# A change to a kernel

A Trainium2 kernel in raw Bass. Each change is traced through the code before it is run; then its result is given, and at the end why.

## The inputs

From the reference program:

~~~python
D_MODEL = 1024
BATCH = 1
SEQ = 1024
DEPTH = 2
DEC_BATCH = 1
DEC_SEQ = 256
PAST_LEN = 128
GRID_W = 64
HD = 64
H_A = 4
Q_LORA = 256
KV_LORA = 128
NOPE_A = 64
ROPE_A = 32
V_A = 64
H_B = 4
DIL_PATTERNS = ((128, 1), (512, 4), (2048, 16))
N_BUCKETS = 32
MAX_DISTANCE = 1024
H_C = 8
KV_C = 2
D_MIX = H_A * V_A + H_B * HD + H_C * HD
IN_SIZES = (Q_LORA, KV_LORA, ROPE_A, H_B * HD, H_B * HD, H_B * HD, H_C * HD, KV_C * HD, KV_C * HD)
N_IN = sum(IN_SIZES)
D_FF = 2816
CONV_W = 3
Q_BLOCK = 128
ROPE_THETA = 10000.0
EPS = 1e-6
kernel_name = 'hybrid_parallel_encoder'
_drawn_inputs = setup_inputs
def setup_inputs(seed: int = 0) -> dict:
    key = jax.random.key(seed)
    ks = jax.random.split(key, 20)
    f32 = jnp.float32
    def nrm(k, shape, scale):
        return jax.random.normal(k, shape, f32) * scale
    def gain(k, shape):
        return 1.0 + 0.05 * jax.random.normal(k, shape, f32)
    return {
        'x_prompt': nrm(ks[0], (BATCH, SEQ, D_MODEL), 1.0),
        'x_sample': nrm(ks[1], (DEC_BATCH, DEC_SEQ, D_MODEL), 1.0),
        'rel_bias': nrm(ks[2], (N_BUCKETS, H_B), 0.5),
        'norm_mix_pre': gain(ks[3], (DEPTH, D_MODEL)),
        'norm_mix_post': gain(ks[4], (DEPTH, D_MODEL)),
        'w_in': nrm(ks[5], (DEPTH, D_MODEL, N_IN), D_MODEL ** -0.5),
        'q_lora_norm': gain(ks[6], (DEPTH, Q_LORA)),
        'w_uq': nrm(ks[7], (DEPTH, Q_LORA, H_A * (NOPE_A + ROPE_A)), Q_LORA ** -0.5),
        'kv_norm': gain(ks[8], (DEPTH, KV_LORA)),
        'w_ukv': nrm(ks[9], (DEPTH, KV_LORA, H_A * (NOPE_A + V_A)), KV_LORA ** -0.5),
        'c_q_norm': gain(ks[10], (DEPTH, HD)),
        'c_k_norm': gain(ks[11], (DEPTH, HD)),
        'w_out': nrm(ks[12], (DEPTH, D_MIX, D_MODEL), D_MIX ** -0.5),
        'norm_ffn_pre': gain(ks[13], (DEPTH, D_MODEL)),
        'norm_ffn_post': gain(ks[14], (DEPTH, D_MODEL)),
        'w_up': nrm(ks[15], (DEPTH, D_MODEL, 2 * D_FF), D_MODEL ** -0.5),
        'conv_w': nrm(ks[16], (DEPTH, CONV_W, 2 * D_FF), CONV_W ** -0.5),
        'conv_b': nrm(ks[17], (DEPTH, 2 * D_FF), 0.01),
        'w_down': nrm(ks[18], (DEPTH, D_FF, D_MODEL), D_FF ** -0.5),
    }
def setup_inputs(seed=0):
    import zlib
    import numpy as np
    out = dict(_drawn_inputs(seed))
    spreads = {}
    factors = {'conv_b': 4.592}
    for name, (base, spread) in spreads.items():
        noise = np.random.default_rng([zlib.crc32(name.encode()), seed]).standard_normal(out[name].shape)
        drawn = base * np.exp(spread * noise) if base else spread * noise
        out[name] = __import__('jax').numpy.asarray(drawn.astype(out[name].dtype))
    for name, factor in factors.items():
        out[name] = (out[name] * factor).astype(out[name].dtype)
    return out
~~~

## The kernel

This version passes the check below. Parts that the changes do not touch are left out, as marked.

~~~python
import math
from contextlib import ExitStack
import numpy as np
import concourse.bass as bass
from concourse import mybir
from concourse.alu_op_type import AluOpType as ALU
F32 = mybir.dt.float32
F32R = mybir.dt.float32r
ACT = mybir.ActivationFunctionType
AX = mybir.AxisListType
P = 128
D = 1024
# ... lines 13 to 16 left out
KC = D // P
NT = T // P
H_A, H_B, H_C = 4, 4, 8
HEADS = H_A + H_B + H_C
# ... lines 21 to 28 left out
LOG_SET = "natural_log_exp_and_others"
# ... lines 30 to 35 left out
G_MIX_PRE, G_MIX_POST, G_FFN_PRE, G_FFN_POST, G_QL, G_KV, G_CQ, G_CK, N_GAINS = 0, 8, 16, 24, 32, 34, 35, 36, 37
N_PARAMS = N_GAINS + 4 * (2 * D_FF // P)
class Ctx:
    pass
def place_buffers(nc, c):
    at = [(nc.sbuf_base + 31) // 32 * 32]
    def take(name, shape, dt=F32):
        t = nc.alloc_sbuf_tensor_at(name, shape, dt, offset=at[0])
        at[0] += 4 * int(np.prod(shape[1:]))
        at[0] = (at[0] + 31) // 32 * 32
        return t
# ... lines 47 to 59 left out
    c.hh = take("hh", [P, KC, T], F32R)
    c.hl = take("hl", [P, KC, T], F32R)
    raw_at = at[0]
    c.raw = [take(f"raw{i}", [P, KC, P]) for i in range(2)]
    wh_at = at[0]
    c.wh = [take(f"wh{i}", [P, KC, P], F32R) for i in range(2)]
    c.wl = [take(f"wl{i}", [P, KC, P], F32R) for i in range(2)]
# ... lines 67 to 77 left out
    at[0] = after_y
# ... lines 79 to 82 left out
    at[0] = cb_at + 4 * 4 * KC * P
# ... lines 84 to 92 left out
    at[0] = arena
# ... lines 94 to 99 left out
    after_common = at[0]
# ... lines 101 to 105 left out
    assert at[0] <= end
    at[0] = after_common
    c.rot = [take(f"rot{i}", [P, T]) for i in range(2)]
    c.st2 = [take(f"st2_{i}", [P, T]) for i in range(2)]
    projections_end = at[0]
    at[0] = raw_at
    q1_1, q2_1 = take("q1_1", [P, T], F32R), take("q2_1", [P, T], F32R)
    assert at[0] >= wh_at
# ... lines 114 to 116 left out
    assert at[0] <= arena
    at[0] = arena
# ... lines 119 to 124 stand in the diff
    c.vl = [take(f"vl{i}", [P, NT, VL_COLS], F32R) for i in range(2)]
    at[0] = max(at[0], projections_end)
# ... lines 127 to 131 left out
    c.mx = take("mx", [P, 8, 2])
    c.m = take("m", [P, 3 * ROW_PITCH])
# ... lines 134 to 142 stand in the diff
    chunk = 4 * T
    c.x_all = nc.alloc_sbuf_tensor_at("x_all", [P, KC, T], F32, offset=h_at + KC * chunk)
    c.out_tok = [nc.alloc_sbuf_tensor_at(f"out_tok{t}", [P, D], F32, offset=h_at + 4 * D * t) for t in range(NT)]
    c.squares = nc.alloc_sbuf_tensor_at("squares", [P, KC, T], F32, offset=h_at)
    at[0] = cb_at
    c.acc_final = [take(f"acc_final{i}", [P, 512]) for i in range(2)]
    c.end_squares = [take(f"end_squares{i}", [P, 512]) for i in range(6)]
    at[0] = cb_at
# ... lines 151 to 153 left out
    assert at[0] <= end, (at[0], end)
# ... lines 155 to 158 left out
def bank(c, b, w=512, rows=slice(0, P), off=0):
    return c.ps[rows, b * 512 + off:b * 512 + off + w]
def end_phase(nc, sems):
    nums = [s.num for s in sems]
    nc.multi_engine_barrier(list(nc.engines), sems_to_clear=range(min(nums), max(nums) + 1))
def product(pe, out, pairs, after_chunk=None):
    for k, (wh, wl, xh, xl) in enumerate(pairs):
        pe.matmul(out, wh, xh, start=(k == 0), stop=False)
        pe.matmul(out, wh, xl, start=False, stop=False)
        last = pe.matmul(out, wl, xh, start=False, stop=(k == len(pairs) - 1))
        if after_chunk and k < len(pairs) - 1:
            after_chunk(k)
    return last
# ... lines 172 to 185 left out
def take_input(nc, c):
# ... lines 187 to 200 left out
    ssq, log, root = (c.row_stats[:, NT * i:NT * (i + 1)] for i in range(3))
# ... lines 202 to 205 left out
    with ExitStack() as ex:
        def sem(name):
            return ex.enter_context(nc.semaphore(name))
# ... lines 209 to 211 left out
        raw_arrived = [sem("raw_arrived0"), sem("raw_arrived1")]
        stored, line_stored = sem("stored"), sem("line_stored")
        squared, logged, rooted, scaled = sem("squared"), sem("logged"), sem("rooted"), sem("scaled")
# ... lines 215 to 221 left out
        w_hi, w_lo, unit_done = sem("w_hi"), sem("w_lo"), sem("unit_done")
        products, added, rows_turned, params, const = sem("products"), sem("added"), sem("rows_turned"), sem("params"), sem("const")
        with nc.Block() as block:
# ... lines 225 to 369 left out
            def _(act):
# ... lines 371 to 392 left out
                def split(n, tile):
                    act.wait_ge(raw_arrived[n % 2], 16 * (n // 2 + 1))
                    act.activation(tile[:], c.raw[n % 2][:], ACT.Copy).then_inc(w_hi, 1)
# ... lines 396 to 410 left out
            def _(dve):
# ... lines 412 to 421 left out
                def scale(t):
# ... lines 423 to 427 left out
                    dve.scalar_tensor_tensor(out=tok, in0=tok, scalar=root[:, t:t + 1], in1=c.gain_cast[:],
                                             op0=ALU.mult, op1=ALU.mult).then_inc(scaled, 1)
                def low(t):
                    for g in range(2):
                        dve.wait_ge(hi_done, 2 * t + g + 1)
                        dve.tensor_tensor(part(c.hl, t, g), turn_bank(SCALED, t, g).rearrange("p (k t) -> p k t", k=4),
                                          part(c.hh, t, g).bitcast(F32), ALU.subtract).then_inc(lo_done, 1)
# ... lines 435 to 471 left out
            def _(pool):
                for i in range(4):
                    hi, lo = (c.next_hi[i], c.next_lo[i]) if i < 2 else (c.wh[i - 2], c.wl[i - 2])
                    pool.wait_ge(w_hi, i + 1)
                    pool.tensor_tensor(lo[:], c.raw[i % 2][:], hi[:].bitcast(F32), ALU.subtract).then_inc(w_lo, 1)
        end_phase(nc, arrived + [ident_in, gain_in, table_in, flip_in, params_in, tiles_in] + raw_arrived +
                  [stored, line_stored, squared, logged, rooted, scaled, turned, kept_dve, kept_act, gain_turned, gain_copied, hi_done, lo_done, w_hi, w_lo, unit_done,
# ... lines 479 to 485 left out
def w_in_chunk(c, L, col):
    return c.w_in[bass.ds(L, 1), :, col:col + P].rearrange("a (k p) n -> p (a k) n", p=P)
HEAD_UNITS = [(QB, 416), (QB + P, 544), (QC, 1184), (QC + P, 1312), (QC + 2 * P, 1440), (QC + 3 * P, 1568), (KC_ROW, 1696),
              (KB, 672), (KB + P, 800), (VB, 928), (VC, 1824), (VB + P, 1056)]
# ... lines 490 to 495 stand in the diff
    return r * ROW_PITCH + qt - ROW_TILES[r][0]
def head_unit(c, L, n):
    return w_in_chunk(c, L, HEAD_UNITS[n][1])
def out_unit(c, L, n):
    return c.w_out[bass.ds(L, 1), :, n * P:n * P + P].rearrange("a (k p) n -> p (a k) n", p=P)
def up_unit(c, L, i, unit):
    col = (i * 2 + unit // 2) * P + (unit % 2) * D_FF
    return c.w_up[bass.ds(L, 1), :, bass.ds(col, P)].rearrange("a (k p) n -> p (a k) n", p=P)
def load_weights(sp, c, n, dst, src, raw_arrived, w_lo, ready=0):
    if n >= 2 + ready:
        sp.wait_ge(w_lo, n - 1 - ready)
    sp.dma_start(dst, src).then_inc(raw_arrived[n % 2], 16)
def split_hi(act, c, n, raw_arrived, w_used, w_hi, part=lambda t: t[:], arrivals=None, ready=0, done=0):
    if (arrivals or n // 2 + 1) > ready // 2:
        act.wait_ge(raw_arrived[n % 2], 16 * ((arrivals or n // 2 + 1) - ready // 2))
    if n >= 2 + done:
        act.wait_ge(w_used, n - 1 - done)
    act.activation(part(c.wh[n % 2]), part(c.raw[n % 2]), ACT.Copy).then_inc(w_hi, 1)
def split_lo(pool, c, n, w_hi, w_lo, part=lambda t: t[:], ready=0):
    pool.wait_ge(w_hi, n + 1 - ready)
    pool.tensor_tensor(part(c.wl[n % 2]), part(c.raw[n % 2]), part(c.wh[n % 2]).bitcast(F32), ALU.subtract).then_inc(w_lo, 1)
def latent_projections(nc, c, L):
# ... lines 518 to 523 left out
    with ExitStack() as ex:
        def sem(name):
            return ex.enter_context(nc.semaphore(name))
# ... lines 527 to 530 left out
        tables, unit_done, evacuated, squared = sem("tables"), sem("unit_done"), sem("evacuated"), sem("squared")
        aux_done, aux_read_act, aux_read_dve = sem("aux_done"), sem("aux_read_act"), sem("aux_read_dve")
        root, normed, lat_hi, lat_lo = sem("root"), sem("normed"), sem("lat_hi"), sem("lat_lo")
        cos_done, roped = sem("cos_done"), sem("roped")
        stored = [sem(f"stored{i}") for i in range(3)]
        with nc.Block() as block:
            @block.sync
            def _(sp):
# ... lines 539 to 549 left out
                sp.dma_start(c.raw[1][:], head_unit(c, L, 1)).then_inc(head_arrived[1], 16)
                sp.wait_ge(q_lo, 1)
                sp.dma_start(c.raw[0][:], head_unit(c, L, 0)).then_inc(head_arrived[0], 16)
# ... lines 553 to 702 left out
def head_projections(nc, c, L):
# ... lines 704 to 707 left out
    with ExitStack() as ex:
        def sem(name):
            return ex.enter_context(nc.semaphore(name))
        raw_arrived = [sem("raw_arrived0"), sem("raw_arrived1")]
        w_hi, w_lo, w_used = sem("w_hi"), sem("w_lo"), sem("w_used")
        tables, evacuated, squared, unit_sum, turned = sem("tables"), sem("evacuated"), sem("squared"), sem("unit_sum"), [sem("turned0"), sem("turned1")]
        sum_read, turn_read, root, cos_done, added, roped = (sem("sum_read"), sem("turn_read"), sem("root"), sem("cos_done"),
                                                             sem("added"), sem("roped"))
        stored, head0 = [sem(f"stored{i}") for i in range(3)], sem("head0")
        with nc.Block() as block:
# ... lines 718 to 892 left out
            def _(dve):
# ... lines 894 to 906 left out
                def first_values(part):
                    tiles, nt = (slice(0, 8), 8) if part == 0 else (slice(8, 10), 2)
# ... lines 909 to 915 left out
                for n in ROPED:
# ... lines 917 to 924 left out
                    dve.wait_ge(root, 3 * r + 3)
# ... lines 926 to 933 left out
def attention(nc, c, L):
# ... lines 935 to 938 left out
    NS = len(STEPS)
# ... lines 940 to 946 left out
    G_TOTAL = HEADS * NS
# ... lines 948 to 959 left out
    def side_work(h, i):
        work = []
        if 0 < h < HEADS and i < NM - max_lead(h):
            work.append(("max", h, max_lead(h) + i))
        if 0 < h + 1 < HEADS and i >= NS - max_lead(h + 1):
# ... lines 965 to 967 left out
        if i == 7 and 0 < h < HEADS:
            work.append(("row", h, 2))
        if i in (15, 17) and 0 < h + 1 < HEADS:
            work.append(("row", h + 1, (i - 15) // 2))
        return work
    side_order = [item for g in range(G_TOTAL) for item in side_work(*divmod(g, NS))]
    side_bank = {item: SIDE + n % 2 for n, item in enumerate(side_order)}
    def ended(g, lag):
        h, i = divmod(g - lag, NS)
        return [3 * h + LAST.index(i)] if 0 <= h < HEADS and i in LAST else []
# ... lines 978 to 981 left out
    with ExitStack() as ex:
        def sem(name):
            return ex.enter_context(nc.semaphore(name))
        q_raw, k_raw, v_raw, consts, q_hi, k_hi, q_lo, k_lo = c.q_raw, c.k_raw, c.v_raw, c.consts, c.q_hi, c.k_hi, c.q_lo, c.k_lo
# ... lines 986 to 992 stand in the diff
            what, h, j = item
            if what == "max":
                return max_taken, NM * h + j + 1
            if what == "values":
                return v_lo, 2 * (kv_count(h) - 1) + j + 1
            return row_copied, 3 * h + j + 1
        with nc.Block() as block:
            @block.sync
            def _(sp):
                sp.wait_ge(c.heads_stored, 16 * 3)
                for h in range(1, HEADS):
# ... lines 1004 to 1033 left out
                                          ap=[[1, P], [1, GW // 2]])
                            sp.dma_start(c.graw[i][:], src).then_inc(table_raw, 16)
# ... lines 1036 to 1044 stand in the diff
                    h, i = divmod(g, NS)
                    block, q0, w, kt, first, last = STEPS[i]
# ... lines 1047 to 1074 left out
                def values(g):
                    h, i = divmod(g, NS)
                    block, q0, w, kt, first, last = STEPS[i]
                    if first and h >= 1:
                        pe.wait_ge(scaled, 3 * (h - 1) + block + 1)
# ... lines 1080 to 1086 left out
                    pe.matmul(out, c.vh[kv(h)][:, kt, :], c.pl[g % RING][:, 0:w], start=False, stop=last).then_inc(pv_done, 1)
# ... lines 1088 to 1122 left out
                for g in range(G_TOTAL + PV_LAG):
                    if 0 <= g < G_TOTAL:
                        scores(g)
                    for item in side_work(*divmod(g, NS)):
                        if n >= 2:
                            pe.wait_ge(*side_read(side_order[n - 2]))
                        what, h, j = item
                        if what == "max":
                            max_scores(h, j, side_bank[item])
                        elif what == "values":
                            turn_values(h, j, side_bank[item])
                        else:
                            turn_row(h, j, side_bank[item])
# ... lines 1136 to 1144 stand in the diff
                        act.wait_ge(k_raw, 32 * (kv_count(h) - 1))
                    if h == 1 and b == 0:
# ... lines 1147 to 1163 left out
                def denominators(o):
                    q0, w, rows = out_block(o)
                    act.wait_ge(pv_done, o // 3 * NS + LAST[o % 3] + 1)
                    if o >= 1:
                        act.wait_ge(scaled, o)
                    act.activation(c.ln_den[0:64, 0:w], bank(c, OB + o % 3, w, slice(64, P)), ACT.Ln).then_inc(ln_done, 1)
                    act.wait_ge(ln_done, o + 1)
                    act.activation(c.rden[0:64, 0:w], c.ln_den[0:64, 0:w], ACT.Exp, scale=-1.0).then_inc(rden_done, 1)
                for g in range(G_END):
                    h, i = divmod(g, NS)
                    if 0 <= g < G_TOTAL:
# ... lines 1175 to 1177 left out
                        if g >= RING:
                            act.wait_ge(pv_done, g - RING + 1)
# ... lines 1180 to 1191 left out
            def _(pool):
                before = [None, None, 0]
                def settle(rows, semaphore, count):
                    if before[0] is not None and before[0] != rows:
                        pool.wait_ge(before[1], before[2])
                    before[:] = [rows, semaphore, count]
# ... lines 1198 to 1205 left out
                def low_q(h, b):
# ... lines 1207 to 1210 left out
                    pool.tensor_tensor(c.q2[h % 3][0:r, t0:t0 + w], c.rq[0:r, t0:t0 + w], c.q1[h % 3][0:r, t0:t0 + w].bitcast(F32),
                                       ALU.subtract).then_inc(q_lo, 1)
                def lo_k(h, b):
# ... lines 1214 to 1225 left out
                    settle((rows.start, rows.stop), k_lo, n)
                    pool.tensor_tensor(out[rows, t0:t0 + w], c.rk[rows, t0:t0 + w], c.k1[kv(h)][rows, t0:t0 + w].bitcast(F32),
                                       ALU.subtract).then_inc(k_lo, 1)
                def lo_table(h, i):
# ... lines 1230 to 1232 left out
                    settle((0, P), table_lo, n)
                    pool.tensor_tensor(c.gl[h % 2][:, sl], c.graw[i][:], c.gh[h % 2][:, sl].bitcast(F32), ALU.subtract).then_inc(table_lo, 1)
                def split_output(o):
                    q0, w, rows = out_block(o)
                    pool.wait_ge(scaled, o + 1)
                    settle((rows.start, rows.stop), out_lo, o + 1)
                    pool.tensor_copy(c.hh[rows, o // 6, q0:q0 + w], c.ot[o % 2][rows, 0:w]).then_inc(out_hi, 1)
                    pool.wait_ge(out_hi, o + 1)
                    pool.tensor_tensor(c.hl[rows, o // 6, q0:q0 + w], c.ot[o % 2][rows, 0:w], c.hh[rows, o // 6, q0:q0 + w].bitcast(F32),
                                       ALU.subtract).then_inc(out_lo, 1)
                def stationary_constants(slot):
                    if slot == 1:
                        pool.wait_ge(c.heads_stored, 16 * 3)
                    settle((96, 97), consts, 3 * slot + 1)
                    pool.memset(c.k1[slot][96:97, :].bitcast(F32), 1.0).then_inc(consts, 1)
# ... lines 1248 to 1253 stand in the diff
                for g in range(G_END):
                    h, i = divmod(g, NS)
                    if h == 0 and i in (3, 4, 5):
                        low_q(1, i - 3)
                    if i in (9, 11, 13) and h + 2 < HEADS:
                        high_q(h + 2, (i - 9) // 2)
                        low_q(h + 2, (i - 9) // 2)
                    if i < 3 and new_kv(h + 1):
# ... lines 1262 to 1267 stand in the diff
            def _(dve):
                def take_max(h, j, b):
# ... lines 1270 to 1287 left out
                def split_values(h, part, b):
                    n = kv_count(h) - 1
                    tiles, nt = (slice(0, 8), 8) if part == 0 else (slice(8, 10), 2)
                    src = bank(c, b, 64 * nt).rearrange("p (t v) -> p t v", v=64)
                    dve.wait_ge(v_turned, 2 * n + part + 1)
                    if h >= 2:
                        dve.wait_ge(pv_done, NS * (h - 1))
                    dve.tensor_copy(c.vh[kv(h)][:, tiles, 0:64], src).then_inc(v_hi, 1)
                    dve.wait_ge(v_hi, 2 * n + part + 1)
                    dve.tensor_tensor(c.vl[kv(h)][:, tiles, 0:64], src, c.vh[kv(h)][:, tiles, 0:64].bitcast(F32), ALU.subtract).then_inc(v_lo, 1)
                def scale_output(o):
                    q0, w, rows = out_block(o)
                    dve.wait_ge(rden_done, o + 1)
                    if o >= 2:
                        dve.wait_ge(out_lo, o - 1)
                    dve.tensor_tensor(c.ot[o % 2][rows, 0:w], bank(c, OB + o % 3, w, slice(0, 64)), c.rden[0:64, 0:w],
                                      ALU.mult).then_inc(scaled, 1)
                for g in range(G_END):
# ... lines 1306 to 1314 left out
                    if 0 <= g < G_TOTAL:
                        w = STEPS[i][2]
                        dve.wait_ge(exp_done, 2 * g + 2)
                        if g >= RING:
                            dve.wait_ge(pv_done, g - RING + 1)
                        dve.tensor_tensor(c.pl[g % RING][:, 0:w], bank(c, ST + g % 3, w), c.ph[g % RING][:, 0:w].bitcast(F32),
                                          ALU.subtract).then_inc(p_low, 1)
                    for o in ended(g, PV_LAG + 2):
# ... lines 1323 to 1329 stand in the diff
    R1, R2 = 6, 7
    SQUARE_BANKS = ((3, 7), (3, 7), (2, 5))
# ... lines 1332 to 1342 left out
    with ExitStack() as ex:
        def sem(name):
            return ex.enter_context(nc.semaphore(name))
        raw_arrived = [sem("raw_arrived0"), sem("raw_arrived1")]
        w_hi, w_lo, unit_done, evacuated, squared, acc_added = (sem("w_hi"), sem("w_lo"), sem("unit_done"), sem("evacuated"),
                                                                sem("squared"), sem("acc_added"))
        summed, logged, root = sem("summed"), sem("logged"), sem("root")
        x_in = [sem(f"x_in{b}") for b in range(3)]
        scaled, added_pool, added_dve, stored = sem("scaled"), sem("added_pool"), sem("added_dve"), sem("stored")
# ... lines 1352 to 1355 left out
        def wait_added(engine, b, k):
            if k in ADD_ON_DVE:
                engine.wait_ge(added_dve, b * len(ADD_ON_DVE) + before(k, ADD_ON_DVE) + 1)
# ... lines 1359 to 1370 stand in the diff
                    sp.dma_start(x_chunk(b, k), c.s_x[:, k, t0:t0 + w]).then_inc(x_in[b], 16)
                def store(b):
                    t0, w = BLOCKS[b]
# ... lines 1374 to 1380 stand in the diff
                for i in range(2):
                    load_raw(KC + i, up_unit(c, L, 0, i))
# ... lines 1383 to 1395 left out
                    load_x(2, k)
                for i in range(2):
# ... lines 1398 to 1404 stand in the diff
                def products(out, n, b, chunks):
                    t0, w = BLOCKS[b]
                    wh, wl = weight(n)
                    for k in chunks:
                        pe.matmul(out, wh[:, k, :], c.hh[:, k, t0:t0 + w], start=(k == 0), stop=False)
                        pe.matmul(out, wh[:, k, :], c.hl[:, k, t0:t0 + w], start=False, stop=False)
                        last = pe.matmul(out, wl[:, k, :], c.hh[:, k, t0:t0 + w], start=False, stop=(k == KC - 1))
# ... lines 1412 to 1419 stand in the diff
                            pe.wait_ge(squared, x - 3)
                        else:
                            pe.wait_ge(acc_added, (KC - 1) * prev_b + prev_n)
                    products(bank(c, OUT_BANKS[x % 4], BLOCKS[b][1]), n, b, range(KC)).then_inc(unit_done, 1)
                def sums(b):
                    w = BLOCKS[b][1]
                    pe.wait_ge(acc_added, (KC - 1) * (b + 1))
                    if b >= 1:
                        pe.wait_ge(scaled, KC * b)
                    pe.matmul(bank(c, R1, w), c.ones[:], c.m_acc[0][:, 0:w], start=True, stop=True).then_inc(summed, 1)
# ... lines 1430 to 1433 left out
                        pe.wait_ge(normed, KC * b)
                    pe.matmul(bank(c, R2, w), c.ones[:], c.m_acc[1][:, 0:w], start=True, stop=True).then_inc(new_summed, 1)
# ... lines 1436 to 1447 stand in the diff
                    if n == 0:
                        sums(0)
# ... lines 1450 to 1464 left out
                wait_low(pe, lo_pool, lo_dve, 2)
                up(0, 2)
# ... lines 1467 to 1491 stand in the diff
                        dst = c.m_acc[0][:, 0:w]
                    else:
                        act.wait_ge(evacuated, x + 1)
                        dst = bank(c, OUT_BANKS[x % 4], w)
                    act.activation(dst, bank(c, OUT_BANKS[x % 4], w), ACT.Square).then_inc(squared, 1)
                def take(n, b):
                    evacuate(n, b)
                    square(n, b)
                def roots(b):
                    r = bank(c, R1, BLOCKS[b][1])
                    act.wait_ge(summed, b + 1)
                    act.activation(r, r, ACT.Ln, scale=1.0 / D, bias=c.eps[:]).then_inc(logged, 1)
                    act.wait_ge(logged, b + 1)
                    act.activation(r, r, ACT.Exp, scale=-0.5).then_inc(root, 1)
                def new_squares(b, chunks):
                    w = BLOCKS[b][1]
                    for k in chunks:
# ... lines 1509 to 1513 left out
                        elif k == 1 and b == 2:
                            act.wait_ge(acc_added, 3 * (KC - 1))
# ... lines 1516 to 1525 left out
                def high(b, chunks):
                    t0, w = BLOCKS[b]
# ... lines 1528 to 1540 stand in the diff
                for n in range(3, KC):
                    take(n, 0)
# ... lines 1543 to 1568 left out
                split(KC)
                new_squares(1, range(6, KC))
                take(5, 2)
                split(KC + 1)
# ... lines 1573 to 1578 left out
                split(KC + 2)
# ... lines 1580 to 1584 left out
                               bias=c.conv[:, 3, 0:1]).then_inc(centred, 1)
            @block.gpsimd
# ... lines 1587 to 1593 stand in the diff
                    for k in range(KC):
                        if k not in ADD_ON_DVE:
                            pool.wait_ge(scaled, KC * b + k + 1)
                            pool.tensor_tensor(y_chunk(b, k), y_chunk(b, k), x_chunk(b, k), ALU.add).then_inc(added_pool, 1)
                def low(b):
                    t0, w = BLOCKS[b]
                    for k in range(KC):
                        if k not in LOW_ON_DVE:
# ... lines 1602 to 1608 stand in the diff
                add(1)
                low_weight(KC)
# ... lines 1611 to 1616 left out
            def _(dve):
                def add_square(n, b):
                    w = BLOCKS[b][1]
                    acc = c.m_acc[0][:, 0:w]
                    dve.wait_ge(squared, KC * b + n + 1)
                    if n >= 2:
                        dve.wait_ge(acc_added, (KC - 1) * b + n - 1)
                    dve.tensor_tensor(acc, acc, bank(c, OUT_BANKS[(KC * b + n) % 4], w), ALU.add).then_inc(acc_added, 1)
                def first_norm(b, between={}):
                    w = BLOCKS[b][1]
                    dve.wait_ge(root, b + 1)
                    for k in range(KC):
                        y = y_chunk(b, k)
                        dve.scalar_tensor_tensor(out=y, in0=bank(c, R1, w), scalar=c.gain[:, G_MIX_POST + k:G_MIX_POST + k + 1],
                                                 in1=y, op0=ALU.mult, op1=ALU.mult).then_inc(scaled, 1)
                        if k - 1 in ADD_ON_DVE:
                            y = y_chunk(b, k - 1)
                            dve.wait_ge(x_in[b], 16 * KC)
                            dve.wait_ge(scaled, KC * b + k)
# ... lines 1636 to 1646 left out
                def second_norm(b, between={}):
# ... lines 1648 to 1650 left out
                    for k in range(KC):
# ... lines 1652 to 1654 left out
                        if k - 1 in LOW_ON_DVE:
                            dve.wait_ge(hi_done, KC * b + k)
                            dve.tensor_tensor(c.hl[:, k - 1, t0:t0 + w], y_chunk(b, k - 1),
                                              c.hh[:, k - 1, t0:t0 + w].bitcast(F32), ALU.subtract).then_inc(lo_dve, 1)
# ... lines 1659 to 1687 left out
                                             in1=c.cb[0][:, t0 + 1:t0 + s], op0=ALU.mult, op1=ALU.add).then_inc(left, 1)
                dve.wait_ge(left, 2)
# ... lines 1690 to 1696 stand in the diff
    DOWN_BANKS = [3, 4, 5, 6, 7] * 4 + [3, 4, 6, 7]
    TAIL_BANKS = [6, 7, 0, 1, 2, 3, 4, 5] + ([0, 1, 2, 3, 0, 1, 2, 3] + [0, 1, 2, 3, 0, 1, 2, 3] if final else
# ... lines 1699 to 1708 left out
    with ExitStack() as ex:
        def sem(name):
            return ex.enter_context(nc.semaphore(name))
        raw_arrived = [sem("raw_arrived0"), sem("raw_arrived1")]
        w_hi, w_lo, w_used = sem("w_hi"), sem("w_lo"), sem("w_used")
# ... lines 1714 to 1716 left out
        act_lo1, last_done, squared, acc_added = sem("act_lo1"), sem("last_done"), sem("squared"), sem("acc_added")
        summed, logged, root, scaled, added, stored = (sem("summed"), sem("logged"), sem("root"), sem("scaled"), sem("added"),
                                                       sem("stored"))
        x_in = [sem(f"x_in{b}") for b in range(3)]
# ... lines 1721 to 1723 left out
        normed, hi_done, lo_pool, lo_dve, unit_done, params = (sem("normed"), sem("hi_done"), sem("lo_pool"), sem("lo_dve"),
                                                               sem("unit_done"), sem("params"))
# ... lines 1726 to 1739 left out
        def wait_added(engine, b, k):
            if final or b < 2:
                engine.wait_ge(added, KC * b + k + 1)
            elif k in SHORT_ADDS_ON_DVE:
                engine.wait_ge(added_dve, before(k, SHORT_ADDS_ON_DVE) + 1)
            else:
                engine.wait_ge(added, KC * b + k - before(k, SHORT_ADDS_ON_DVE) + 1)
        def end_square(b, k):
            return c.end_squares[3 * (b % 2) + k - ADDED_SQUARES][:, 0:BLOCKS[b][1]]
        def wait_product_read(engine, u):
            b, o = tail_block(u)
            if o == 0 or o >= ADDED_SQUARES:
                engine.wait_ge(down_added, (FF_PAIRS - 1) * 24 + u + 1)
            else:
                engine.wait_ge(acc_added, (ADDED_SQUARES - 1) * b + o)
        def wait_copied(engine, n):
# ... lines 1756 to 1759 left out
        with nc.Block() as block:
# ... lines 1761 to 1804 left out
            def _(pe):
# ... lines 1806 to 1832 left out
                def last_products(u, k):
# ... lines 1834 to 1836 left out
                    wh, wl = c.wh[s][:, o, :], c.wl[s][:, o, :]
# ... lines 1838 to 1878 left out
                def unit(m, b, chunks):
                    t0, w = BLOCKS[b]
                    o, wh, wl = bank(c, 3 * m + b, w), c.next_hi[m], c.next_lo[m]
# ... lines 1882 to 1968 left out
            def split(act, n, slot, parity, raws, wait=True, slot_used=True, units=1):
                if wait:
                    act.wait_ge(raw_arrived[parity], 16 * (raws - 2))
                if slot_used:
                    act.wait_ge(w_used, n - 4)
                act.activation(c.wh[slot][:], c.raw[parity][:], ACT.Copy).then_inc(w_hi, units)
# ... lines 1975 to 2170 left out
            def _(dve):
# ... lines 2172 to 2237 left out
                def second_scale(b, chunks):
                    w = BLOCKS[b][1]
                    at = (L + 1) * N_PARAMS + G_MIX_PRE
# ... lines 2241 to 2335 left out
        end_phase(nc, raw_arrived + [w_hi, w_lo, w_used, centred, shifted, gelu_done, gated, act_hi, act_lo,
                                     down_done, down_added, cleared, left, act_lo1, last_done, squared, acc_added, summed, logged,
                                     root, scaled, added, stored] + x_in + x_out + [turned, copied_act, copied_dve, new_squared, new_part,
                                     new_logged, new_root, normed, hi_done, lo_pool, lo_dve, unit_done, params, added_dve])
def encoder(nc, c):
    c.s_x = nc.dram_tensor("residual", (P, KC, T), F32, kind="Internal").ap()
    c.s_z = nc.dram_tensor("heads", (Z_ROWS, T), F32, kind="Internal").ap()
    c.s_line = nc.dram_tensor("distance_lines", (H_B, N_DIST), F32, kind="Internal").ap()
    place_buffers(nc, c)
    c.latents_stored = nc.alloc_semaphore("latents_stored")
    c.heads_stored = nc.alloc_semaphore("heads_stored")
    c.q_raw = nc.alloc_semaphore("q_raw")
    c.k_raw = nc.alloc_semaphore("k_raw")
    c.v_raw = nc.alloc_semaphore("v_raw")
    c.consts = nc.alloc_semaphore("consts")
    c.q_hi = nc.alloc_semaphore("q_hi")
    c.k_hi = nc.alloc_semaphore("k_hi")
    c.q_lo = nc.alloc_semaphore("q_lo")
    c.k_lo = nc.alloc_semaphore("k_lo")
    c.v_turned = nc.alloc_semaphore("v_turned")
    c.v_hi = nc.alloc_semaphore("v_hi")
    c.v_lo = nc.alloc_semaphore("v_lo")
    c.max_scored = nc.alloc_semaphore("max_scored")
    c.max_taken = nc.alloc_semaphore("max_taken")
    c.max_ready = nc.alloc_semaphore("max_ready")
# ... lines 2361 to 2366 stand in the diff
        head_projections(nc, c, L)
        attention(nc, c, L)
        project_and_normalise(nc, c, L)
        gated_mlp(nc, c, L, L == DEPTH - 1)
# ... lines 2371 to 2433 left out
~~~

## The check

Each version is built for the chip and then run in the instruction-level simulator with its race detector on. The run must end, and the outputs must be finite and agree with the reference within bounds. A version can fail by a data race, a semaphore race, a deadlock, NaN or inf, wrong values, a read of memory that it has not written, or a refusal by the build. The simulator fills memory that was never written with NaN and refuses most reads of bytes that still belong to an earlier tile.

## Change 1, to the kernel above

~~~diff
--- before.py
+++ after.py
@@ -119,6 +119,7 @@
     k1_1, k2_1, q1_2 = take("k1_1", [P, T], F32R), take("k2_1", [P, T], F32R), take("q1_2", [P, T], F32R)
     c.q1 = [take("q1_0", [P, T], F32R), q1_1, q1_2]
     c.q2 = [take("q2_0", [P, T], F32R), q2_1, take("q2_2", [P, T], F32R)]
+    k1_0_at = at[0]
     c.k1 = [take("k1_0", [P, T], F32R), k1_1]
     c.k2 = [take("k2_0", [P, T], F32R), k2_1]
     c.vh = [take(f"vh{i}", [P, NT, P], F32R) for i in range(2)]
@@ -134,9 +135,10 @@
     assert at[0] <= end, (at[0], end)
     at[0] = arena
     c.my = [take(f"my{i}", [P, KC, 512]) for i in range(2)]
-    c.mw_hi, c.mw_lo = list(c.wh[0:2]), list(c.wl[0:2])
-    c.mw_hi += [take(f"mw_hi{n}", [P, KC, P], F32R) for n in range(2, KC)]
-    c.mw_lo += [take(f"mw_lo{n}", [P, KC, P], F32R) for n in range(2, KC)]
+    assert at[0] >= k1_0_at
+    tiles = [take(f"mw{n}", [P, KC, P], F32R) for n in range(12)]
+    c.mw_hi = [tiles[n] for n in (0, 6, 8, 10, 2, 4)] + c.wh[0:2]
+    c.mw_lo = [tiles[n] for n in (1, 7, 9, 11, 3, 5)] + c.wl[0:2]
     c.mx_ring = [take(f"mx_ring{i}", [P, 512]) for i in range(5)]
     c.m_acc = [take(f"m_acc{i}", [P, 512]) for i in range(2)]
     assert at[0] <= end, (at[0], end)
@@ -490,6 +492,7 @@
 MAXES = [(qt, 512 * kb, 512, kb) for qt in range(8) for kb in range(2)]
 MAXES[8:8] = [(8, 1024, 256, 2), (9, 1024, 256, 2)]
 NM = len(MAXES)
+OUT_EARLY = 4
 ROW_TILES = ((0, 4), (8, 10), (4, 8))
 def max_column(qt):
     r = 1 if qt >= 8 else 2 * (qt // 4)
@@ -986,7 +989,7 @@
         v_turned, v_hi, v_lo, max_scored, max_taken, max_ready = c.v_turned, c.v_hi, c.v_lo, c.max_scored, c.max_taken, c.max_ready
         row_turned, row_copied, m_padded = c.row_turned, c.row_copied, c.m_padded
         table_raw, k_hi_low, table_hi, table_lo = sem("table_raw"), sem("k_hi_low"), sem("table_hi"), sem("table_lo")
-        weights = sem("weights")
+        weights, out_w_hi, out_w_lo = [sem("weights0"), sem("weights1")], sem("out_w_hi"), sem("out_w_lo")
         scored, exp_done, p_low, pv_done = sem("scored"), sem("exp_done"), sem("p_low"), sem("pv_done")
         ln_done, rden_done, scaled, out_hi, out_lo = sem("ln_done"), sem("rden_done"), sem("scaled"), sem("out_hi"), sem("out_lo")
         def side_read(item):
@@ -1036,9 +1039,12 @@
                     sp.wait_ge(v_turned, 2 * n)
                     sp.dma_start(c.vt[0:64, :], c.s_z[vrow:vrow + 64, :]).then_inc(v_raw, 16)
                 sp.wait_ge(scored, NS * 14)
+                for n in range(OUT_EARLY + 2):
+                    if n >= 2:
+                        sp.wait_ge(out_w_lo, n - 1)
+                    sp.dma_start(c.raw[n % 2][:], out_unit(c, L, n)).then_inc(weights[n % 2], 16)
                 for i in range(2):
-                    sp.dma_start(c.raw[i][:], out_unit(c, L, i)).then_inc(weights, 16)
-                sp.wait_ge(weights, 32)
+                    sp.wait_ge(weights[i], 16 * (OUT_EARLY // 2 + 1))
             @block.tensor
             def _(pe):
                 def scores(g):
@@ -1136,9 +1142,14 @@
                         n += 1
                     if g >= PV_LAG:
                         values(g - PV_LAG)
+                for item in side_order[-2:]:
+                    pe.wait_ge(*side_read(item))
+                pe.wait_ge(out_w_lo, 1)
+                pe.wait_ge(out_lo, 3 * (HEADS - 1) + 1)
+                product(pe, bank(c, 1), [(c.mw_hi[0][:, k, :], c.mw_lo[0][:, k, :], c.hh[:, k, 0:512], c.hl[:, k, 0:512])
+                                         for k in range(KC)]).then_inc(c.early_unit, 1)
             @block.scalar
             def _(act):
-                act.preload_act_table_set(LOG_SET)
                 def split_k(h, b):
                     t0, w = BLOCKS[b]
                     if h >= 1:
@@ -1248,6 +1259,13 @@
                     settle((0, P), consts, 3 * slot + 3)
                     pool.memset(c.vh[slot][:, :, 64:P].bitcast(F32), 1.0).then_inc(consts, 1)
                     pool.memset(c.vl[slot][:, :, 64:VL_COLS].bitcast(F32), 0.0).then_inc(consts, 1)
+                def split_out_weights(n):
+                    pool.wait_ge(weights[n % 2], 16 * (n // 2 + 1))
+                    settle((0, P), out_w_hi, n + 1)
+                    pool.tensor_copy(c.mw_hi[n][:], c.raw[n % 2][:]).then_inc(out_w_hi, 1)
+                    pool.wait_ge(out_w_hi, n + 1)
+                    settle((0, P), out_w_lo, n + 1)
+                    pool.tensor_tensor(c.mw_lo[n][:], c.raw[n % 2][:], c.mw_hi[n][:].bitcast(F32), ALU.subtract).then_inc(out_w_lo, 1)
                 for b in range(3):
                     high_q(1, b)
                 stationary_constants(1)
@@ -1262,6 +1280,8 @@
                         lo_k(h + 1, i)
                     if i in (4, 5) and kind(h + 1) == "B":
                         lo_table(h + 1, i - 4)
+                    if i in (5, 11) and h in (HEADS - 2, HEADS - 1):
+                        split_out_weights(2 * (h - HEADS + 2) + i // 11)
                     for o in ended(g, PV_LAG + 3):
                         split_output(o)
             @block.vector
@@ -1323,7 +1343,7 @@
                         scale_output(o)
         end_phase(nc, [c.latents_stored, c.heads_stored, q_raw, k_raw, v_raw, table_raw, consts, q_hi, k_hi, k_hi_low, q_lo, k_lo, table_hi, table_lo, v_turned, v_hi,
                        v_lo, max_scored, max_taken, max_ready, row_turned, row_copied, scored, exp_done, p_low, m_padded,
-                       pv_done, ln_done, rden_done, scaled, out_hi, out_lo, weights])
+                       pv_done, ln_done, rden_done, scaled, out_hi, out_lo, out_w_hi, out_w_lo] + weights)
 def project_and_normalise(nc, c, L):
     ADD_ON_DVE = (2, 4, 6)
     OUT_BANKS = (1, 2, 4, 5)
@@ -1359,12 +1379,21 @@
             else:
                 engine.wait_ge(added_pool, b * (KC - len(ADD_ON_DVE)) + k - before(k, ADD_ON_DVE) + 1)
         def weight(n):
-            return (c.mw_hi[n], c.mw_lo[n]) if n < KC else (c.wh[n - KC], c.wl[n - KC])
+            if n == KC + 2:
+                return c.wh[2], c.wl[2]
+            return c.mw_hi[n % KC], c.mw_lo[n % KC]
+        def split_count(n):
+            return n - OUT_EARLY + 1
+        def wait_unit(engine, x):
+            if x == 0:
+                engine.wait_ge(c.early_unit, 1)
+            else:
+                engine.wait_ge(unit_done, x)
         with nc.Block() as block:
             @block.sync
             def _(sp):
                 def load_raw(n, src):
-                    sp.wait_ge(w_lo, n - 1)
+                    sp.wait_ge(w_lo, split_count(n - 2))
                     sp.dma_start(c.raw[n % 2][:], src).then_inc(raw_arrived[n % 2], 16)
                 def load_x(b, k):
                     t0, w = BLOCKS[b]
@@ -1374,7 +1403,7 @@
                     for k in range(KC):
                         wait_added(sp, b, k)
                         sp.dma_start(c.s_x[:, k, t0:t0 + w], y_chunk(b, k)).then_inc(stored, 16)
-                for n in range(2, KC):
+                for n in range(OUT_EARLY + 2, KC):
                     load_raw(n, out_unit(c, L, n))
                 for k in range(KC):
                     load_x(0, k)
@@ -1398,7 +1427,7 @@
                     load_raw(KC + 2 + i, up_unit(c, L, 0, 2 + i))
                 store(2)
                 for i in range(2):
-                    sp.wait_ge(raw_arrived[i], 16 * 5)
+                    sp.wait_ge(raw_arrived[i], 16 * 3)
                 sp.wait_ge(stored, 16 * 3 * KC)
             @block.tensor
             def _(pe):
@@ -1412,8 +1441,8 @@
                     return last
                 def out(n, b):
                     x = KC * b + n
-                    if b == 0:
-                        pe.wait_ge(w_lo, n + 1)
+                    if b == 0 and n >= OUT_EARLY:
+                        pe.wait_ge(w_lo, split_count(n))
                     if x >= 4:
                         prev_b, prev_n = divmod(x - 4, KC)
                         if prev_n == 0:
@@ -1436,12 +1465,12 @@
                 def up(u, b, chunks=4, between=None):
                     o = bank(c, 3 * u + b, BLOCKS[b][1])
                     if b == 0:
-                        pe.wait_ge(w_lo, KC + u + 1)
+                        pe.wait_ge(w_lo, split_count(KC + u))
                     products(o, KC + u, b, range(chunks))
                     if between:
                         between()
                     products(o, KC + u, b, range(chunks, KC)).then_inc(up_done, 1)
-                for n in range(KC):
+                for n in range(1, KC):
                     out(n, 0)
                 for n in range(KC):
                     out(n, 1)
@@ -1467,25 +1496,24 @@
                 up(1, 2)
             @block.scalar
             def _(act):
-                act.preload_act_table_set(LOG_SET)
                 def split(n):
-                    if n >= 2:
-                        act.wait_ge(raw_arrived[n % 2], 16 * (n // 2))
+                    if n >= OUT_EARLY + 2:
+                        act.wait_ge(raw_arrived[n % 2], 16 * ((n - OUT_EARLY) // 2))
                     if n >= KC:
-                        act.wait_ge(unit_done, 2 * KC + n - KC + 1 if n < KC + 2 else 3 * KC)
+                        wait_unit(act, 2 * KC + n - KC if n < KC + 2 else 3 * KC - 1)
                     act.activation(weight(n)[0][:], c.raw[n % 2][:], ACT.Copy).then_inc(w_hi, 1)
                 def evacuate(n, b):
                     x = KC * b + n
                     w = BLOCKS[b][1]
                     src = bank(c, OUT_BANKS[x % 4], w)
-                    act.wait_ge(unit_done, x + 1)
+                    wait_unit(act, x)
                     if b == 1 and n >= 5:
                         act.wait_ge(new_added, KC - 1)
                     act.activation(y_chunk(b, n), src, ACT.Copy).then_inc(evacuated, 1)
                 def square(n, b):
                     x = KC * b + n
                     w = BLOCKS[b][1]
-                    act.wait_ge(unit_done, x + 1)
+                    wait_unit(act, x)
                     if n == 0:
                         if b >= 1:
                             act.wait_ge(summed, b)
@@ -1528,13 +1556,10 @@
                     for k in chunks:
                         act.wait_ge(normed, KC * b + k + 1)
                         act.activation(c.hh[:, k, t0:t0 + w], y_chunk(b, k), ACT.Copy).then_inc(hi_done, 1)
-                for n in range(3):
-                    split(n)
                 take(0, 0)
-                split(3)
                 split(4)
+                split(5)
                 take(1, 0)
-                split(5)
                 split(6)
                 take(2, 0)
                 split(7)
@@ -1587,7 +1612,7 @@
             def _(pool):
                 def low_weight(n):
                     wh, wl = weight(n)
-                    pool.wait_ge(w_hi, n + 1)
+                    pool.wait_ge(w_hi, split_count(n))
                     pool.tensor_tensor(wl[:], c.raw[n % 2][:], wh[:].bitcast(F32), ALU.subtract).then_inc(w_lo, 1)
                 def add(b):
                     pool.wait_ge(x_in[b], 16 * KC)
@@ -1602,7 +1627,7 @@
                             pool.wait_ge(hi_done, KC * b + k + 1)
                             pool.tensor_tensor(c.hl[:, k, t0:t0 + w], y_chunk(b, k), c.hh[:, k, t0:t0 + w].bitcast(F32),
                                                ALU.subtract).then_inc(lo_pool, 1)
-                for n in range(KC):
+                for n in range(OUT_EARLY, KC):
                     low_weight(n)
                 add(0)
                 low(0)
@@ -1690,7 +1715,7 @@
                 for t0, s in SEGS:
                     dve.scalar_tensor_tensor(out=c.cb[0][:, t0:t0 + s - 1], in0=unit_psum(c, 0, t0 + 1, t0 + s), scalar=c.conv[:, 2, 0:1],
                                              in1=c.cb[0][:, t0:t0 + s - 1], op0=ALU.mult, op1=ALU.add).then_inc(shifted, 1)
-        end_phase(nc, raw_arrived + [w_hi, w_lo, unit_done, evacuated, squared, acc_added, summed, logged, root] + x_in +
+        end_phase(nc, raw_arrived + [c.early_unit, w_hi, w_lo, unit_done, evacuated, squared, acc_added, summed, logged, root] + x_in +
                   [scaled, added_pool, added_dve, stored, new_squared, new_added, new_summed, new_logged, new_root,
                    normed, hi_done, lo_pool, lo_dve, up_done, centred, left, shifted])
 def gated_mlp(nc, c, L, final):
@@ -2361,6 +2386,7 @@
     c.row_turned = nc.alloc_semaphore("row_turned")
     c.row_copied = nc.alloc_semaphore("row_copied")
     c.m_padded = nc.alloc_semaphore("m_padded")
+    c.early_unit = nc.alloc_semaphore("early_unit")
     take_input(nc, c)
     for L in range(DEPTH):
         latent_projections(nc, c, L)
~~~

### Trace

1. The hunks, in order.
 - place_buffers: `k1_0_at` is recorded. Twelve `mw` tiles follow `my`, regrouped: `mw_hi[0..3]` are tiles 0, 6, 8, 10, `mw_lo[0..3]` are tiles 1, 7, 9, 11, and indices 6 and 7 are `c.wh[0:2]` and `c.wl[0:2]`.
 - `OUT_EARLY = 4`.
 - attention: `weights` becomes two semaphores; `out_w_hi` and `out_w_lo` are new. SP loads six output units into `raw`. PE ends with one product into bank 1, incrementing `c.early_unit`. The ACT preload goes. Pool gains `split_out_weights` at heads 14 and 15. The end_phase list changes.
 - project_and_normalise: `weight`, `split_count`, `wait_unit`, load counts, final waits, split order, low_weight range; a second preload goes; `c.early_unit` joins its end_phase list.
 - encoder: `c.early_unit = nc.alloc_semaphore("early_unit")` after `m_padded`.

2. Placement. T is 1280, so a [P, T] tile has 5120 bytes. From `arena`: k1_1 0, k2_1 5120, q1_2 10240, q1_0 15360, q2_0 20480, q2_2 25600, k1_0 30720, k2_0 35840 to 40960, vh0 to 46080, vh1 to 51200, then vl0 and vl1. `my` takes 2 * 16384 = 32768, so `assert at[0] >= k1_0_at` holds (32768 >= 30720). Tiles 0 and 1 are 32768 to 40960, inside k1_0 and k2_0. Tiles 2 to 5 end at 57344 and cover vh and vl; none is written in attention. Tiles 6 to 11 are 57344 to 81920. VL_COLS and the buffers of lines 127 to 131 are left out, so what lies under 6 to 11 cannot be read. There were twelve such tiles before, so the total is unchanged.

3. Are k1_0 and k2_0 dead when tiles 0 and 1 are written? `split_out_weights(0)` runs at h = 14, i = 5. With KV_C = 2, heads 8 to 11 share one key set and heads 12 to 15 the next. That is the tenth set, and with alternating slots it sits in slot 1. The weight DMA waits `scored >= NS * 14`, so all scores through head 13 are done; slot 0 last served head 11. This closes, with the helper `kv` itself unprinted.

4. Is `raw` free? It shares bytes with q1_1 and q2_1, slot h % 3 = 1, last used by head 13. `sp.wait_ge(scored, NS * 14)` covers that, and `h + 2 < HEADS` stops later q writes. Loads: n = 0, 1 at once; n = 2 needs out_w_lo 1; n = 5 needs 4. Each parity receives 0, 2, 4 or 1, 3, 5, making 48, and SP waits 16 * (4 // 2 + 1) = 48. Pool waits 16, 16, 32, 32 for n = 0 to 3. Units 4 and 5 remain in raw for the next phase. Counts agree.

5. Pool's arguments: h = 14 gives 0 + 5 // 11 = 0 and 1; h = 15 gives 2 and 3. It copies into an F32R tile and then subtracts, with a wait on `out_w_hi` between, and `settle` keeps ordering across row changes. SBUF operands only, legal for GpSimd. The wait cannot loop back: PE reaching the last score of head 13 needs only Pool work from earlier g.

6. The early product: `out_lo >= 3 * 15 + 1 = 46` means split_output(45), head 15's first ended block, finished. ROW_TILES puts tiles 0 to 3 first, matching columns 0:512. `out_w_lo >= 1` gives mw[0]. Waits on `side_order[-2:]` free the two side banks; SIDE's value is left out, so that bank 1 is one of them stays unshown.

7. Project counts. Unit x = 0 is no longer issued (`range(1, KC)`), so unit x done means unit_done >= x, as `wait_unit` writes. split(8) waits 16, which is out(0, 2), the last reader of mw[0]; split(9) waits 17; split(10) waits 23. load_raw(6) waits w_lo 1 (unit 4), load_raw(8) waits 3 (unit 6). raw_arrived: n = 6 waits 16, n = 8 waits 32, n = 10 waits 48; final waits are 48, from three loads per parity. All agree.

8. ACT order: take(0, 0), split(4), split(5), take(1, 0), split(6). PE's out(4, 0) needs w_lo 1, after split(4); out(1..3) need no split. No cycle, provided take(0, 0) passes. Its first wait is `engine.wait_ge(c.early_unit, 1)`.

9. Does the value 1 of `c.early_unit` survive until that wait? It is incremented by PE in attention and waited on in the next phase, with attention's end_phase between. That list omits it. But the function reads `nums = [s.num for s in sems]` and clears `range(min(nums), max(nums) + 1)`, a span rather than the list.

10. The span in attention: the list holds `c.latents_stored` through `m_padded`, allocated in encoder, and the phase's locals such as `table_raw`, `scored` and `weights`, allocated later inside the ExitStack. `c.early_unit` is allocated after `m_padded` and before every local. With numbers handed out in order, rising or falling, its number lies between `m_padded` and the locals, so inside the span. The number allocator is not printed; only an order placing locals on the other side of the encoder's semaphores would spare it.

11. Could the increment come after the clear? It belongs to the last matmul on PE, before `nc.multi_engine_barrier(list(nc.engines), ...)`, in which PE takes part. The barrier's purpose is to clear once the engines have arrived, so the 1 is wiped. No other line increments `early_unit` in project_and_normalise, which skips out(0, 0).

12. Consequence: ACT stands at `wait_unit(act, 0)` in take(0, 0). It never issues split(4), w_lo stays 0, SP waits in load_raw(6), Pool waits in low_weight(4), and PE stops at out(4, 0) on `w_lo >= 1`. The phase cannot end, in layer 0 already.

13. Weighing: weight counts, reuse and the removed preloads show no wrong number. The bytes under tiles 6 to 11 remain an unseen possibility of a race. The wiped `early_unit` occurs on every schedule under in-order numbering and stops the run. The forecast is a hang in the first project_and_normalise.

Verdict before the run: it deadlocks (chance of passing: 19 in 100).

### Result

The version deadlocked.

~~~text
DeadlockException: Deadlock detected!
simulate(): machine quiescent with 15 timeline(s) still parked — deadlock:
  Core 0: PL waits for ACT, ACT waits for PE, PE waits for PL.
  The program has branches, so an instruction said to be still to come may never run.
  Core 0: PL is stuck at I-12593 (TensorTensor, kernel.py:1616): w_hi (Sem221) is 0 and must be >= 1. ACT I-12314 (Activati
~~~

## Trying a fix

Steps 9 to 12 found it. PL at line 1616 is `low_weight(4)`: Sem221, `w_hi`, is 0 where 1 is needed. ACT waits for PE's wiped `c.early_unit`. The message is cut at ACT. Allocating it before `c.latents_stored` puts it outside attention's cleared span.

~~~diff
--- before.py
+++ after.py
@@ -2368,4 +2368,5 @@
     c.s_line = nc.dram_tensor("distance_lines", (H_B, N_DIST), F32, kind="Internal").ap()
     place_buffers(nc, c)
+    c.early_unit = nc.alloc_semaphore("early_unit")
     c.latents_stored = nc.alloc_semaphore("latents_stored")
     c.heads_stored = nc.alloc_semaphore("heads_stored")
@@ -2387,5 +2388,4 @@
     c.row_copied = nc.alloc_semaphore("row_copied")
     c.m_padded = nc.alloc_semaphore("m_padded")
-    c.early_unit = nc.alloc_semaphore("early_unit")
     take_input(nc, c)
     for L in range(DEPTH):
~~~

With numbers handed out in order, attention's span begins at `c.latents_stored` and spares `c.early_unit`, so ACT receives its 1. The project phase then clears it for layer 1; its wider span also covers the encoder's other semaphores, which attention has already cleared. The semaphore total is unchanged. The remaining risks are the allocator's unseen order, the bytes under tiles 6 to 11, and bank 1's unseen owner. The printed counts agree, so a pass is likelier. Chance of passing: 82 in 100.

The patched version failed with a data race.

~~~text
RaceCondition: Single-core race (core 0)
WRITE(wh2_69) without proper synchronization with prior op READ(mw7_148) which is PE instruction #4423, but this WRITE is only synchronized with PE instructions through #4402.
Prior Instruction I-12183 :  PE Matmult out=[dt.float32@ps_set+1536:[[4096, 128], [1, 512]]] in=[dt.float32r@hh_58_set:[[10240, 128], [1, 512]], dt.float32r@mw7_148_set:[[1024, 128], [1, 128]]] start_tensor_calc=False stop_tensor_calc=False tile_size=(128, 128) tile_position=(0, 0) 
Current Instruction I-12550 : ACT Activation wait:S[unit_done]>=23 out=[dt.float32r@wh2_69_set:[[1024, 128], [1, 1024]]] in=[dt.float32@raw0_60_set:[[1024, 128], [1, 1024]], 0, 1, 0] func=ActivationFunctionType.Copy  update:S[w_hi]++1
~~~

### A second try, on top of the first

The first fault is gone: ACT passes the early unit, and a race it hid shows. The Matmult writes `ps_set+1536`, bank 3, so it is `up(1, 0)`, unit KC + 1 = 9. The change's `c.mw_hi[n % KC], c.mw_lo[n % KC]` puts that unit in tiles 6 and 7, and the message shows `wh2` sharing bytes with `mw7`. `split(KC + 2)` writes `wh2` after `unit_done >= 23`, which covers out(7, 2) but not the later read 4423. Unit 9 needs bytes apart from `wh2`. `c.wh[1]`, `c.wl[1]`, its home before the change, qualify; giving them index 5 makes out(5, 2), x = 21, their last earlier reader. ACT's `take(5, 2)` already waits for it, whereas waiting in `split(KC + 2)` for the up products could likely deadlock.

~~~diff
--- before.py
+++ after.py
@@ -138,6 +138,6 @@
     assert at[0] >= k1_0_at
     tiles = [take(f"mw{n}", [P, KC, P], F32R) for n in range(12)]
-    c.mw_hi = [tiles[n] for n in (0, 6, 8, 10, 2, 4)] + c.wh[0:2]
-    c.mw_lo = [tiles[n] for n in (1, 7, 9, 11, 3, 5)] + c.wl[0:2]
+    c.mw_hi = [tiles[n] for n in (0, 6, 8, 10)] + c.wh[0:2] + [tiles[n] for n in (2, 4)]
+    c.mw_lo = [tiles[n] for n in (1, 7, 9, 11)] + c.wl[0:2] + [tiles[n] for n in (3, 5)]
     c.mx_ring = [take(f"mx_ring{i}", [P, 512]) for i in range(5)]
     c.m_acc = [take(f"m_acc{i}", [P, 512]) for i in range(2)]
@@ -1382,4 +1382,6 @@
             if n == KC + 2:
                 return c.wh[2], c.wl[2]
+            if n == KC + 1:
+                return c.mw_hi[5], c.mw_lo[5]
             return c.mw_hi[n % KC], c.mw_lo[n % KC]
         def split_count(n):
@@ -1501,5 +1503,5 @@
                         act.wait_ge(raw_arrived[n % 2], 16 * ((n - OUT_EARLY) // 2))
                     if n >= KC:
-                        wait_unit(act, 2 * KC + n - KC if n < KC + 2 else 3 * KC - 1)
+                        wait_unit(act, {KC: 2 * KC, KC + 1: 2 * KC + 5, KC + 2: 3 * KC - 1}[n])
                     act.activation(weight(n)[0][:], c.raw[n % 2][:], ACT.Copy).then_inc(w_hi, 1)
                 def evacuate(n, b):
~~~

Unit 9 now lies in its old bytes, clear of `wh2`, and `split(KC + 1)` waits for unit 21, which `take(5, 2)` just before it already required, so no new stall arises. Indices 4 to 7 are written only in this phase, so reordering them is harmless, and the space total stays the same. Unit 8 stays in tiles 0 and 1; an unseen overlap with `wl[2]` or `cb[0]`, or a fault in the next phase, is the remaining risk. Chance of passing: 80 in 100.

The patched version passed the check.

The run confirms both repairs: the deadlock and the race on `wh2` are gone. The patch cures them. Unit 9's split now waits for unit 21 instead of 17, which `take(5, 2)` on ACT already demanded, so no order is added, and every part of the early work is kept. The swap of indices 4 to 7 was not tested apart from the other two hunks, and the patched version was not run on a chip.

## Why change 1 failed

Two rules decide the case. `end_phase` clears `range(min(nums), max(nums) + 1)`, so a semaphore numbered between two listed ones is cleared although the list omits it. Before the change unit 0 was issued, counted and waited for within one phase, so no value had to outlive the clear.

The second rule concerns bytes. A compute engine's write into shared bytes has to be ordered after every earlier reader of whatever they hold now. For `split(KC + 2)`, the wait for `3 * KC - 1` covers the output units, which is enough only while no up unit's weights lie under `wh[2]`. Before the change units 8 and 9 lay in `c.wh[0:2]` and `c.wl[0:2]`, and the old wait for `3 * KC` was enough. The change gave index 1, with tile 7, a new tenant that is read after the output units.

A chip would hang on the first fault too (not run): the clear is part of the program, and the Trainium skill's page on debugging hangs names an unsatisfiable semaphore wait as a cause. On the second, nothing would hold the write back from the matmuls that still read tile 7.

The trace in hindsight. The forecast was right. Steps 9 to 12 decided it: the cleared span, the place of the allocation, and the wait in `take(0, 0)`. The runs fit step 10's in-order numbering, which rested on an unprinted allocator; step 3 leaned on the unprinted `kv`, and step 6 on the unprinted `SIDE`. Step 13's doubt about the bytes under tiles 6 to 11 proved sound, in a form it did not spell out: `wh[2]` shares bytes with tile 7. Step 7 set `split(9)` and `split(10)` against the earlier readers, the output products, where the counts 17 and 23 hold. It did not ask whether the up products that read unit 9 end before `split(10)` writes; that question leads to the second fault. Step 13's sentence that the weight reuse shows no wrong number was therefore false: with unit 9 in tiles 6 and 7, the count 23 before the write to `wh[2]` is too low.

To carry over. When a semaphore is to keep its value across a phase whose end clears a range from the lowest to the highest listed number, check where it was allocated, not only whether the list names it. When data moves to other bytes, check its own readers too against the next write into whatever shares those bytes.
